# A change to a kernel

A Trainium2 kernel in raw Bass. Each change is traced through the code before it is run; then its result is given, and at the end why.

## The inputs

From the reference program:

~~~python
D_MODEL = 1024
BATCH = 1
SEQ = 256
DEPTH = 2
N_MIXERS = 2
N_POOL_LAYERS = (DEPTH + 1) // 2
N_MOBA_LAYERS = DEPTH // 2
POOL_WINDOWS = (2, 4, 8, 16)
N_POOL_GROUPS = len(POOL_WINDOWS)
POOL_GROUP = D_MODEL // N_POOL_GROUPS
HEAD_DIM = 64
N_HEADS = D_MODEL // HEAD_DIM
MOBA_BLOCK = 256
MOBA_TOPK = 3
Q_CHUNK = 128
NUM_BUCKETS = 32
MAX_DISTANCE = 1024
D_FF = 4 * D_MODEL
EPS = 1e-6
DEPTH_2 = 1
D_CONV = 1024
CONV_K = 31
D_RNN = 1280
LRU_HEADS = 16
LRU_BLOCK = D_RNN // LRU_HEADS
LRU_CONV_K = 4
LRU_C = 8.0
D_FF_2 = ((int(math.ceil(8 * D_MODEL / 3)) + 255) // 256) * 256
IN_SPLITS = (2 * D_CONV, D_RNN, D_RNN, D_MODEL, D_MODEL)
D_IN = sum(IN_SPLITS)
_drawn_inputs = setup_inputs
def setup_inputs(seed=0):
    out = dict(first_inputs(seed))
    for name, value in second_inputs(seed + 1).items():
        if name != "x":
            out[name + "_2"] = value
    return out
def setup_inputs(seed=0):
    import zlib
    import numpy as np
    out = dict(_drawn_inputs(seed))
    spreads = {}
    factors = {'norm_mix': 7.384,
     'norm_mlp': 3.835,
     'pool_scale': 3.608,
     'norm1_g_2': 4.959,
     'b_in_2': 3.388,
     'conv_dw_b_2': 12.495,
     'conv_ln_g_2': 142.965,
     'conv_ln_b_2': 132.477,
     'conv_b_out_2': 92.867,
     'lru_conv_b_2': 12.586,
     'lru_ba_2': 55.546,
     'lru_bx_2': 46.045,
     'norm2_g_2': 17.816,
     'norm_f_g_2': 23.239}
    for name, (base, spread) in spreads.items():
        noise = np.random.default_rng([zlib.crc32(name.encode()), seed]).standard_normal(out[name].shape)
        drawn = base * np.exp(spread * noise) if base else spread * noise
        out[name] = __import__('jax').numpy.asarray(drawn.astype(out[name].dtype))
    for name, factor in factors.items():
        out[name] = (out[name] * factor).astype(out[name].dtype)
    return out
~~~

## The kernel

This version passes the check below. Parts that the changes do not touch are left out, as marked.

~~~python
from contextlib import ExitStack, contextmanager
import math
import numpy as np
import concourse.bass as bass
from concourse import mybir
ALU = mybir.AluOpType
ACT = mybir.ActivationFunctionType
AX = mybir.AxisListType
F32 = mybir.dt.float32
F32R = mybir.dt.float32r
P = 128
SEQ = 256
D = 1024
DC = D // P
FFC = 4 * D // P
RC = 1280 // P
F2C = 2816 // P
# ... lines 18 to 21 left out
UT = 8
PAIR = 2 * UT * P
RAW = 4
HL = 4
LINE, HALF = 128, 16
ROW = 288
HI_LEAD = 4
LO_LEAD = 3
PHASES = [("pool", 2, 8), ("up0", 32, 32), ("down0", 32, 8), ("qkv", 24, 24), ("o", 8, 8),
          ("up1", 32, 32), ("down1", 32, 8), ("glu", 16, 16), ("rx", 10, 10), ("rg", 10, 10),
# ... lines 32 to 37 stand in the diff
def _phases():
    units = tiles = by_vector = by_scalar = 0
    for name, u, t in PHASES:
        U0[name], B0[name], T0[name], A0[name] = units, tiles, by_vector, by_scalar
        if name == "glu":
            NATIVE.update(range(units + GLU_SPLIT, units + u))
        if name in WHOLE:
            NATIVE.update(range(units, units + u))
# ... lines 46 to 51 left out
N_UNITS = _phases()
N_PAIRS = N_UNITS // 2
def slot_user(u):
    return max(n for n in range(u) if n not in NATIVE and n % HL == u % HL)
def splits(u):
    return u + 1 - sum(n <= u for n in NATIVE)
def count_of(name, i, j):
    if isinstance(i, int):
        return splits(U0[name] + 8 * i + j)
    return 8 * i + splits(U0[name] + j)
# ... lines 62 to 67 left out
LRU_TILES, LAST_TILES = second_half(RC), second_half(F2C)
LRU_UNIT, LAST_UNIT = ({m: len(t) // UT + max(n for n, mk in enumerate(t) if mk[0] == m) // UT for m in range(4, 8)}
                       for t in (LRU_TILES, LAST_TILES))
W2_DONE = {11: (0, 1), 12: (2, 3)}
W2_DONE.update({min(LAST_UNIT[m] + 1, 21): (m,) for m in range(4, 8)})
# ... lines 73 to 107 left out
ROWS = 4
# ... lines 109 to 112 left out
ROW_COUNT = [ROWS if g is None else len(kinds) for kinds, g in BATCHES]
# ... lines 114 to 117 left out
def rows_of(b):
    kinds, g = BATCHES[b]
    return [(kinds, p) for p in range(ROWS)] if g is None else [(8 * kind, g) for kind in kinds]
DOTS = [(base, p) for p in range(4) for base in (8 * G2, 48 + 8 * SC1, 48 + 8 * SH1)] + [(48 + 8 * G2, p) for p in range(4)]
DOTS_AT = {("down0", 8 * p + at): 3 * p + n for p in range(4) for n, at in enumerate((1, 2, 5))}
DOTS_AT.update({("down1", 8 * p): 12 + p for p in range(4)})
# ... lines 124 to 129 left out
def build(nc, weights, w_mod, w_dots, c_row, x_in, vectors, rel_bias, buckets, inv_count, identity, out):
    scratch = nc.dram_tensor("bias_by_distance", [HEADS, 384], F32, kind="Internal").ap()
    with ExitStack() as ctx:
        def sb(name, shape, dt=F32, where=ctx):
            return where.enter_context(nc.sbuf_tensor(name, shape, dt))
        def sem(name):
            return ctx.enter_context(nc.semaphore(name))
        def half_line(name, where=ctx):
            where.enter_context(nc.sbuf_tensor(f"{name}_half_line", [P, HALF], F32, align_bytes=LINE))
        raw = sb("raw", [P, RAW, PAIR])
        w_hi = ctx.enter_context(nc.sbuf_tensor("w_hi", [P, HL, UT * P], F32R, align_bytes=LINE))
        w_lo = sb("w_lo", [P, HL, UT * P], F32R)
# ... lines 142 to 150 left out
        modv = sb("modv", [P, 96])
# ... lines 152 to 173 left out
        with ExitStack() as part:
# ... lines 175 to 181 left out
            rbx = sb("rbx", [33, HEADS], F32, part)
            bkt = sb("bkt", [33, 384], F32, part)
            bydist = sb("bydist", [HEADS, 384], F32, part)
            half_line("pool", part)
            pool_w_hi = sb("pool_w_hi", [P, 2, UT * P], F32R, part)
            pool_w_lo = sb("pool_w_lo", [P, 2, UT * P], F32R, part)
            pool_hi = sb("pool_hi", [P, DC, SEQ], F32R, part)
# ... lines 189 to 196 stand in the diff
            vT = sb("vT", [P, 2, SEQ], F32, part)
            vtok = sb("vtok", [P, 2, SEQ], F32, part)
            toep = sb("toep", [P, 2, 2, 384], F32, part)
            logit = sb("logit", [P, 2, 384], F32, part)
            prob = sb("prob", [P, 2, 384], F32, part)
            probn = sb("probn", [P, 2, 384], F32, part)
            pT = sb("pT", [P, 2, 384], F32, part)
# ... lines 204 to 208 left out
        with ExitStack() as part:
# ... lines 210 to 219 left out
            y = sb("y", [P, DC, SEQ], F32, part)
            grg = sb("grg", [P, RC, SEQ], F32, part)
            rt = sb("rt", [P, RC, SEQ], F32, part)
            ig = sb("ig", [P, RC, SEQ], F32, part)
            av = sb("av", [P, RC, SEQ], F32, part)
            sga = sb("sga", [P, DC, SEQ], F32, part)
            h32 = sga
# ... lines 227 to 234 stand in the diff
        banks = four + [s_banks[:, e, :] for e in range(2)] + [ctx.enter_context(nc.psum_tensor(f"bank{b}", [P, 512], F32)) for b in (6, 7)]
        row_banks, col_bank, pool_bank, stat_bank = (banks[4], banks[6]), banks[5], banks[7], banks[6]
        v_bank, t_banks, o_bank = banks[6], (banks[7], banks[6]), banks[3]
        landed = [sem(f"landed{k}") for k in range(RAW)]
        hi_done = sem("hi_done")
# ... lines 240 to 245 stand in the diff
        c_row_in, c_row_act = sem("c_row_in"), sem("c_row_act")
        mod_dots = sem("mod_dots")
        mod_copied = sem("mod_copied")
        mod_cols = sem("mod_cols")
        mod_read = sem("mod_read")
        x_in_s, vec_in, small_in, inv_in = sem("x_in_s"), sem("vec_in"), sem("small_in"), sem("inv_in")
        consts = sem("consts")
# ... lines 253 to 310 left out
        f_silu, f_prod, f_hi_done, f_lo_done = sem("f_silu"), sem("f_prod"), sem("f_hi_done"), sem("f_lo_done")
# ... lines 312 to 314 left out
        def loop_units(eng, name, step, end=None):
            n = PHASES[[p[0] for p in PHASES].index(name)][1] if end is None else end
# ... lines 317 to 326 left out
        def out_bank(name, v):
            if name in ("down0", "down1"):
                return banks[v % 2]
            if name == "qkv":
                return banks[v % 3]
            if name == "w2":
                return banks[v]
            if name == "up0" and v in (4, 5, 6):
                return (banks[5], banks[7], banks[4])[v - 4]
            if name == "lru" and 4 <= v < 7:
                return (banks[4], banks[5], banks[7])[v - 4]
            return banks[(B0[name] + v) % 4]
        def freed(name, v):
            v -= 4
            if v < 0:
                at = [p[0] for p in PHASES].index(name) - 1
                name = PHASES[at][0]
                v += PHASES[at][2]
            if name == "glu" and v >= GLU_SPLIT:
                return u_done, v // 2 + 1
            if name in ACT_READS:
                return act_read, A0[name] + v + 1
            return tile_read, T0[name] + v + 1
        def one(i, k=1):
            return bass.ds(i, k) if not isinstance(i, int) else slice(i, i + k)
        def chunk(t, i, w=SEQ):
            return t[:, one(i), 0:w].rearrange("p a n -> p (a n)")
        def reverse(t):
            step, count = t.ap[0]
            return bass.AP(t.tensor, t.offset + P - 1, [[step, count], [P, 2], [-1, P]])
        block = ctx.enter_context(nc.Block())
        @block.sync
        def _(sp):
            sp.dma_start(x[:], x_in).then_inc(x_in_s, 16)
            sp.dma_start(vec[:], vectors).then_inc(vec_in, 16)
            def piece(q):
# ... lines 363 to 369 left out
                src = w_mod if kind == "rows" else w_dots
                sp.dma_start(mod_raw[:, s, :], src[one(n)].rearrange("a p n -> p (a n)")).then_inc(mod_in[s], 16)
            def pair(p, s, base=0):
                if not isinstance(p, int):
                    sp.wait_ge(lo_done, 2 * (p - RAW) + 2 - base)
                elif p >= RAW and 2 * (p - RAW) in NATIVE:
                    sp.wait_ge(pe_units, 2 * (p - RAW) + 2)
# ... lines 377 to 386 left out
            sp.dma_start(invc[:], bass.AP(inv_count.tensor, 0, [[0, P], [SEQ, 4], [1, 16]])).then_inc(inv_in, 16)
# ... lines 388 to 398 left out
            def pair_and_pieces(p):
                pair(p, p % RAW)
                if p == 9:
                    sp.dma_start(c_all[:], bass.AP(c_row.tensor, 0, [[0, P], [1, D]])).then_inc(c_row_in, 16)
                for q in pieces_after(p):
                    piece(q)
            for p in range(3, U0["qkv"] // 2):
                pair_and_pieces(p)
            def toeplitz(a):
                if a >= 2:
                    sp.wait_ge(logit_done, a - 1)
                for seg, base in ((slice(0, 128), 128), (slice(128, 384), 0)):
                    src = bass.AP(scratch.tensor, base + 2 * 384 * a,
                                  [[1, P], [384, 2], [1, seg.stop - seg.start]])
                    sp.dma_start(toep[:, a % 2, :, seg], src).then_inc(toep_in[a % 2], 16)
            sp.wait_ge(bias_out, 16)
            p0 = U0["qkv"] // 2
            for n in range(12):
                pair_and_pieces(p0 + n)
                if n == 3:
                    sp.wait_ge(pe_units, U0["qkv"])
# ... lines 420 to 425 left out
            loops = (U0["glu"] // 2 - p0) // RAW
# ... lines 427 to 441 left out
        def _(pool):
# ... lines 443 to 450 left out
            pool.wait_ge(pe_units, U0["glu"])
            nc.gpsimd.memset(rx[:, :, 0:RTAPS - 1], 0.0).then_inc(pads, 1)
            nc.gpsimd.memset(u[:, :, 0:TAPS - 1], 0.0).then_inc(pads, 1)
        @block.tensor
        def _(pe):
            def product(dst, slot, s, r_hi, r_lo, start, stop, w=(w_hi, w_lo)):
                by_high(dst, slot, s, r_hi, r_lo, start, w)
                return by_low(dst, slot, s, r_hi, stop, w)
            def by_high(dst, slot, s, r_hi, r_lo, start, w=(w_hi, w_lo)):
# ... lines 460 to 465 stand in the diff
            def high_ready(name, i, j):
                pe.wait_ge(hi_done, count_of(name, i, j))
            def low_ready(name, i, j):
                pe.wait_ge(lo_done, count_of(name, i, j))
            def unit_ready(name, i, j):
                high_ready(name, i, j)
                low_ready(name, i, j)
            def row(b, r):
# ... lines 474 to 480 left out
                for k in range(DC):
                    c = k % 4
                    mm = pe.matmul(row_bank[32 * c:32 * c + 32, 0:SEQ], cz[:, k, 31 - r:63 - r],
                                   mod_raw[:, n % SLOTS, SEQ * k:SEQ * (k + 1)], start=r == 0 and k < 4,
                                   stop=r == ROW_COUNT[b] - 1 and k >= 4, tile_position=(0, 32 * c), skip_group_check=True)
                mm.then_inc(mod_rows, 1)
# ... lines 487 to 489 left out
            def cols(b):
# ... lines 491 to 493 left out
                for half in range(2):
                    mm = pe.matmul(col_bank[:, ROWS * half:ROWS * half + ROWS], mod_row[:, b % 2, half * P:(half + 1) * P],
                                   pick[:], start=True, stop=True)
                mm.then_inc(mod_cols, 1)
# ... lines 498 to 502 left out
            def stats(ready, src, at=0, dst=stat_bank):
                pe.wait_ge(*ready)
                pe.matmul(dst[:, at:at + SEQ], ones[:], src[:], start=True, stop=True).then_inc(stat_mm, 1)
            pe.wait_ge(consts, 8)
            pe.wait_ge(c_act, 1)
            def pool_group(g):
                unit_ready("pool", 0, g // 2)
                pe.wait_ge(pool_in, g + 1)
                if g:
                    pe.wait_ge(tile_read, 2 * g)
                for m in (2 * g, 2 * g + 1):
                    for kk in range(2):
                        mm = product(pool_bank[:, SEQ * (m % 2):SEQ * (m % 2 + 1)], g // 2, 2 * (m % 4) + kk, pool_hi[:, 2 * g + kk, :],
                                     pool_lo[:, 2 * g + kk, :], kk == 0, kk == 1, (pool_w_hi, pool_w_lo))
                mm.then_inc(pool_mm, 1)
            def early(g, units=range(4)):
                pe.wait_ge(shift_done, g + 1)
                for j in units:
                    unit_ready("up0", 0, j)
                    for k in (2 * g, 2 * g + 1):
                        pe.wait_ge(xg_lo_done, k + 1)
                        mm = product(out_bank("up0", j)[:, 0:SEQ + 2], (U0["up0"] + j) % HL, k, xg_hi[:, k, 0:SEQ + 2],
                                     xg_lo[:, k, 0:SEQ + 2], k == 0, k == DC - 1)
                    if j == 0 and g in (0, 2):
                        mm.then_inc(pe_units, 1)
                    if g == 3:
                        mm.then_inc(pe_units, 1)
# ... lines 530 to 536 left out
            pe.matmul(banks[0][0:HEADS, 0:384], rbx[:], bkt[:], start=True, stop=True).then_inc(bias_mm, 1)
# ... lines 538 to 573 left out
            def whole(name, i, j, r_hi, r_lo, n, ready=None):
                high_ready(name, i, j)
                if name == "qkv":
                    pe.wait_ge(tile_read, T0[name] + 8 * i + j - 2)
                elif name == "up0" and i == 0 and j in (4, 5, 6):
                    pe.wait_ge(*((mod_read, HEAD), (tile_read, T0["up0"]), (mod_copied, HEAD))[j - 4])
                elif name in ("rx", "conv", "mix") or name == "glu" and 8 * i + j >= 4:
                    pe.wait_ge(*freed(name, 8 * i + j))
                else:
                    pe.wait_ge(tile_read, 8 * i + (T0[name] + j - 3))
                dst = out_bank(name, 8 * i + j if name in ("up0", "qkv") else j)
                for k in range(DC):
                    if j == 0 and ready is not None:
                        pe.wait_ge(ready[0], ready[1] + k + 1)
                    by_high(dst[:, 0:n], (U0[name] + j) % HL, k, r_hi[:, k, 0:n], r_lo[:, k, 0:n], k == 0)
                low_ready(name, i, j)
                for k in range(DC):
                    mm = by_low(dst[:, 0:n], (U0[name] + j) % HL, k, r_hi[:, k, 0:n], k == DC - 1)
                mm.then_inc(pe_units, 1)
            def down(name, i, j):
                high_ready(name, i, j)
                base = 0 if name == "down0" else 32
                dst = out_bank(name, j // 4)
                if j % 4 == 0:
                    pe.wait_ge(tile_read, 2 * i + (T0[name] + j // 4 - 1))
                for s in range(UT):
# ... lines 600 to 606 stand in the diff
                    mm = by_low(dst[:, 0:SEQ], (U0[name] + j) % HL, s, hid_hi[:, k, :], k == FFC - 1)
                mm.then_inc(pe_units, 1)
                if name == "down0":
                    mod_work(name, 8 * i + j)
            def first_down(name):
                pe.wait_ge(tile_read, T0[name])
                if name == "down0":
# ... lines 614 to 617 left out
            def up_phase(name):
                pe.wait_ge(tile_read, T0[name])
                sums = (acc_done, 8 if name == "up0" else 26)
                pe.wait_ge(shift_done, 4 if name == "up0" else 6)
                def step(i, j):
                    whole(name, i, j, xg_hi, xg_lo, SEQ + 2, (xg_lo_done, 0 if name == "up0" else 16))
                    if isinstance(i, int):
# ... lines 625 to 635 left out
            first_down("down0")
            def scores(a):
# ... lines 638 to 645 left out
                for e, r in enumerate(heads):
                    mm = pe.matmul(s_banks[:, e, 128:384], qT[r, a % 2, 128:256], kT[r, a % 2, :], start=True, stop=True)
                mm.then_inc(score_done, 1)
# ... lines 649 to 656 left out
            def turn(a):
# ... lines 658 to 660 left out
                for e in range(2):
                    if e == 1:
                        pe.wait_ge(vt_copied, a + 1)
                    for b in range(3):
                        mm = pe.transpose(t_banks[e][:, b * P:(b + 1) * P], probn[:, e, b * P:(b + 1) * P], ident[:])
                    mm.then_inc(pt_done, 1)
            def weigh(a):
# ... lines 668 to 670 left out
                for e in range(2):
                    dst = o_bank[64 * e:64 * e + 64, :]
                    pe.matmul(dst[:, 0:256], vtok[:, a % 2, 64 * e:64 * e + 64], pT[:, e, 0:256], start=True, stop=False,
                              skip_group_check=True)
                    mm = pe.matmul(dst[:, 128:256], vtok[:, a % 2, 128 + 64 * e:192 + 64 * e], pT[:, e, 256:384],
                                   start=False, stop=True, skip_group_check=True)
                mm.then_inc(pv_done, 1)
            def o_part(j, chunks):
                unit_ready("o", 0, j)
                pe.wait_ge(tile_read, T0["o"] + max(0, j - 3))
                for k in chunks:
                    pe.wait_ge(o_lo_done, k + 1)
                    mm = product(out_bank("o", j)[:, 0:SEQ], (U0["o"] + j) % HL, k, o_hi[:, k, :], o_lo[:, k, :], k == 0, k == DC - 1)
                    if k == DC - 1:
                        mm.then_inc(pe_units, 1)
            pe.wait_ge(tile_read, T0["qkv"])
# ... lines 687 to 717 left out
            first_down("down1")
            def native(name, v, src):
                at = U0[name] + v
                slot = (at // 2) % RAW
                pe.wait_ge(landed[slot], 16 * (at // 8 + 1))
                pe.wait_ge(*freed(name, v))
                for k in range(DC):
                    mm = pe.matmul(out_bank(name, v)[:, 0:SEQ], raw[:, slot, ((at % 2) * UT + k) * P:((at % 2) * UT + k + 1) * P],
                                   src[:, k, 0:SEQ], start=k == 0, stop=k == DC - 1)
                mm.then_inc(pe_units, 1)
            pe.wait_ge(tile_read, T0["glu"])
# ... lines 729 to 743 left out
            for n, (m, which, k, start, stop) in enumerate(GATES):
# ... lines 745 to 747 left out
                if start:
                    pe.wait_ge(act_lo_done, max(gate_tiles()[m]) + 1)
                    pe.wait_ge(*freed("gates", g))
                mm = product(out_bank("gates", g)[:, 0:SEQ], (U0["gates"] + w) % HL, s, act_hi[:, k, :], act_lo[:, k, :],
                             start, stop)
                g += stop
                if n == len(GATES) - 1 or GATE_AT[n + 1][1] == 0:
                    mm.then_inc(pe_units, 1)
# ... lines 756 to 759 left out
            def lru(v):
                at, q = U0["lru"] + v, v % 5
                slot = (at // 2) % RAW
                pe.wait_ge(landed[slot], 16 * (at // 8 + 1))
                if v < 5:
                    pe.wait_ge(hb_done, q + 1)
                for s in range(UT):
                    m, k = (s % 4, 2 * q + s // 4) if v < 5 else LRU_TILES[UT * q + s]
                    if k == 0 and (m < 4 or m == 7):
                        pe.wait_ge(*freed("lru", m))
# ... lines 770 to 776 stand in the diff
                    k, m = 2 * r + s // 4, 4 * h + s % 4
# ... lines 778 to 789 stand in the diff
                if v == 2:
                    stats((stat_in, 2), acc2)
                if v == 5:
                    stats((stat_in, 3), acc2)
            for j in range(8):
                whole("conv", 0, j, xg_hi, xg_lo, SEQ, (ln_lo, 0))
            for j in range(8):
                whole("mix", 0, j, act_hi, act_lo, SEQ, (act_lo_done, RC))
            for j in range(8):
                whole("ffn", 0, j, xg_hi, xg_lo, SEQ, (xg_lo_done, 32))
                if j == 0:
                    stats((acc_done, 44), acc)
            with pe.Fori(1, 5) as i:
                for j in range(8):
                    whole("ffn", i, j, xg_hi, xg_lo, SEQ)
# ... lines 805 to 816 stand in the diff
                    mm = by_low(banks[m][:, 0:SEQ], (U0["w2"] + v) % HL, s, f_hi[:, k, :], k == F2C - 1)
                mm.then_inc(pe_units, 1)
            stats((acc_done, 53), acc, dst=banks[0])
        @block.scalar
        def _(act):
            def split(name, i, j):
                at = U0[name] + j + HI_LEAD
                if isinstance(i, int) and (8 * i + at >= N_UNITS or 8 * i + at in NATIVE):
                    return
                slot = (at // 2) % RAW
                act.wait_ge(landed[slot], 16 * i + 16 * (at // 8 + 1))
                if not isinstance(i, int):
                    act.wait_ge(pe_units, 8 * i + at - HL + 1)
                elif 8 * i + at >= U0["up0"] + HL:
                    act.wait_ge(pe_units, slot_user(8 * i + at) + 1)
                act.activation(pool_w_hi[:, at, :] if name == "pool" and at < 2 else w_hi[:, at % HL, :], raw[:, slot, (at % 2) * UT * P:(at % 2 + 1) * UT * P],
# ... lines 833 to 858 left out
            def modulated(g, b):
                act.wait_ge(xr_done, g + 1)
                act.wait_ge(gain_done, b + 1)
                for m in (2 * g, 2 * g + 1):
                    act.activation(h_pad[:, m, 16:], h_pad[:, m, 16:], ACT.Identity, bias=modv[:, 8 * SH1 + m:8 * SH1 + m + 1],
                                   scale=gain[:, 0, m:m + 1]).then_inc(h_done, 1)
            def high_square(g, b):
                act.wait_ge(gain_done, b + 1)
                for m in (2 * g, 2 * g + 1):
                    act.wait_ge(tile_read, m + 1)
# ... lines 869 to 896 left out
            def res_square(name, n, i, j, gains, m_end=None):
                m = 2 * i + j
                act.wait_ge(tile_read, 2 * i + (T0[name] + j + 1))
                if name == "down0":
                    act.wait_ge(gain_done, HEAD + 1 + m // 2)
                if gains is not None:
                    act.activation(chunk(xg_hi, m), chunk(x, m), ACT.Copy, scale=gains(m)).then_inc(xg_hi_done, 1)
                if name == "down1":
                    act.activation(sq[:, 0, :], chunk(x, m), ACT.Square)
                    act.activation(sq[:, 1, :], chunk(x, m), ACT.Square, scale=col_at("norm_final", m)).then_inc(sq_done, 1)
                else:
                    act.activation(sq[:, j % 2, :], chunk(x, m), ACT.Square).then_inc(sq_done, 1)
            def col_at(name, m):
                return vec[:, bass.ds(m + VEC[name], 1)] if not isinstance(m, int) else col(name, m)
            def gain_at(n):
                return lambda m: gain[:, n, one(m)]
            def up(name, i, j):
                act.wait_ge(tile_read, 8 * i + (T0[name] + j + 1))
# ... lines 915 to 918 left out
                if isinstance(i, int):
# ... lines 920 to 938 left out
            def down(name, i, j, n, gains):
                if j % 4 == 3:
                    res_square(name, n, i, j // 4, gains)
                if name == "down0":
# ... lines 943 to 945 left out
            for v in range(32):
                down("down0", v // 8, v % 8, 1, gain_at(2))
# ... lines 948 to 961 left out
            def projected(j, part):
                v = 3 * j + part
                act.wait_ge(tile_read, T0["qkv"] + v + 1)
# ... lines 965 to 997 left out
            loop_units(act, "down1", lambda i, j: down("down1", i, j, 3, lambda m: gain1[:, one(m)]))
            def activate(name, n, k, dst, func, b):
                act.wait_ge(tile_read, T0[name] + n + 1)
                act.activation(dst, ab[:, n % 2, 0:SEQ], func, bias=col("b_in", b)).then_inc(z_done, 1)
            def activate_psum(name, n, dst, func, b):
                act.wait_ge(pe_units, U0[name] + n + 1)
                act.activation(dst, out_bank(name, n)[:, 0:SEQ], func, bias=col("b_in", b)).then_inc(act_read, 1)
# ... lines 1005 to 1015 left out
            for v in range(16):
# ... lines 1017 to 1023 left out
                if v % 2 == 1:
                    if m >= 2:
                        act.wait_ge(u_done, m - 1)
                    if v < GLU_SPLIT:
                        act.wait_ge(tile_read, T0["glu"] + v + 1)
                        src = ab[:, 1, 0:SEQ]
                    else:
                        act.wait_ge(pe_units, U0["glu"] + v + 1)
                        src = out_bank("glu", v)[:, 0:SEQ]
                    act.activation(sq[:, m % 2, :], src, ACT.Sigmoid, bias=col("b_in", v)).then_inc(z_done, 1)
# ... lines 1034 to 1046 left out
            act.wait_ge(pe_units, U0["rg"])
# ... lines 1048 to 1057 left out
            for v in range(GATE_UNITS):
                while g < 20 and GATE_DONE[g] == v:
                    m, which = g // 2, g % 2
                    act.wait_ge(pe_units, U0["gates"] + v + 1)
                    act.activation((rt, ig)[which][:, m, :], out_bank("gates", g)[:, 0:SEQ], ACT.Sigmoid,
# ... lines 1063 to 1069 left out
            act.wait_ge(pe_units, U0["gb"])
# ... lines 1071 to 1103 left out
            def ffn(i, j):
                if j % 2 == 0:
                    act.wait_ge(tile_read, 8 * i + (T0["ffn"] + j + 1))
# ... lines 1107 to 1118 left out
            for v in range(22):
                for m in W2_DONE.get(v, ()):
                    res_square("w2", 5, 0, m, None)
                split("w2", v // 8, v % 8)
            root(9)
        @block.vector
        def _(ve):
# ... lines 1126 to 1130 left out
            def split(name, i, j):
                at = U0[name] + j + LO_LEAD
                if isinstance(i, int) and (8 * i + at >= N_UNITS or 8 * i + at in NATIVE):
                    return
                slot = (at // 2) % RAW
                ve.wait_ge(hi_done, count_of(name, i, j + LO_LEAD))
                hi, lo = (pool_w_hi[:, at, :], pool_w_lo[:, at, :]) if name == "pool" and at < 2 else (w_hi[:, at % HL, :], w_lo[:, at % HL, :])
                ve.tensor_tensor(lo, raw[:, slot, (at % 2) * UT * P:(at % 2 + 1) * UT * P], hi.bitcast(F32), ALU.subtract).then_inc(lo_done, 1)
            def rsqrt(n, dst, first=True):
# ... lines 1140 to 1142 left out
                link(ve.tensor_scalar(newt[:, 0, :], newt[:, 0, :], -0.5, 1.5, ALU.mult, ALU.add))
                link(ve.tensor_tensor(dst, newt[:, 1, :], newt[:, 0, :], ALU.mult))
            def variance(n, nv, src):
                ve.wait_ge(stat_mm, n)
                ve.tensor_scalar(var[:], src[:, 0:SEQ], 1.0 / D, EPS, ALU.mult, ALU.add).then_inc(var_done, 1)
            def norm(n, nv, dst, src=stat_bank):
                variance(n, nv, src)
                rsqrt(nv, dst)
            def over_chunks(t):
                return t.rearrange("p c t -> p t c")
            def mod_group(b):
                kinds, g = BATCHES[b]
                n = ROW_COUNT[b]
                def of(t, at=0):
                    if g is None:
# ... lines 1158 to 1160 left out
                src = col_bank[:, 0:8].rearrange("p (h r) -> p r h", h=2)[:, 0:n, :]
                ve.tensor_tensor(of(modv), src, of(vec, VEC["b_mod"]), ALU.add).then_inc(mod_read, 1)
# ... lines 1163 to 1168 left out
            def dots(d):
# ... lines 1170 to 1174 left out
                for half in range(2):
                    w = mod_raw[:, n % SLOTS, half * D:(half + 1) * D]
                    ve.tensor_tensor_reduce(w, w, c_all[:], 1.0, col("b_mod", at + half), ALU.mult, ALU.add,
                                            accum_out=modv[:, at + half:at + half + 1]).then_inc(mod_dots, 1)
                ve.wait_ge(mod_dots, 2 * d + 2)
                if base == 48 + 8 * SC1:
                    ve.scalar_tensor_tensor(gain[:, 2, 2 * p:2 * p + 2], modv[:, at:at + 2], 1.0, col("norm_mix", 8 + 2 * p, 2), ALU.add,
                                            ALU.mult).then_inc(gain_done, 1)
                    ve.wait_ge(gain_done, HEAD + 1 + p)
            def make_gain(n, sc, norm_col):
                ve.scalar_tensor_tensor(gain[:, n, :], modv[:, sc:sc + DC], 1.0, norm_col, ALU.add, ALU.mult).then_inc(gain_done, 1)
            def shift(at, m=0, n=DC):
                src = modv[:, at + m:at + m + n].rearrange("p (c a) -> p c a", a=1).broadcast_to((P, n, 2))
                hi, lo = (t[:, m:m + n, SEQ:SEQ + 2] for t in (xg_hi, xg_lo))
                link(ve.tensor_copy(hi, src))
                ve.tensor_tensor(lo, src, hi.bitcast(F32), ALU.subtract).then_inc(shift_done, 1)
            def softplus():
                ve.wait_ge(c_act, 3)
                link(ve.tensor_scalar(sp[:, 2, :], sp[:, 1, :], 2.0, None, ALU.add))
# ... lines 1194 to 1196 left out
                link(ve.tensor_scalar(sp[:, 4, :], sp[:, 3, :], 1.0 / 17, 1.0 / 15, ALU.mult, ALU.add))
                for k in (13, 11, 9, 7, 5, 3, 1):
                    link(ve.tensor_tensor(sp[:, 4, :], sp[:, 4, :], sp[:, 3, :], ALU.mult))
                    link(ve.tensor_scalar(sp[:, 4, :], sp[:, 4, :], 1.0 / k, None, ALU.add))
                link(ve.scalar_tensor_tensor(sp[:, 5, :], sp[:, 4, :], 2.0, sp[:, 2, :], ALU.mult, ALU.mult))
                link(ve.tensor_scalar(sp[:, 4, :], col("lam", 0, RC), -1.0, 0.0, ALU.mult, ALU.max))
                link(ve.tensor_tensor(sp[:, 5, :], sp[:, 5, :], sp[:, 4, :], ALU.add))
# ... lines 1204 to 1206 left out
            ve.tensor_reduce(acc[:], over_chunks(h_pad[:, :, 16:]), AX.X, ALU.add).then_inc(stat_in, 1)
# ... lines 1208 to 1214 left out
            def pool_gain(g, b):
                mod_group(b)
                c = slice(2 * g, 2 * g + 2)
                ve.scalar_tensor_tensor(gain[:, 0, c], modv[:, 8 * SC1 + 2 * g:8 * SC1 + 2 * g + 2], 1.0, col("norm_mix", 2 * g, 2), ALU.add,
                                        ALU.mult).then_inc(gain_done, 1)
                link(ve.tensor_tensor(gate0[:, c], modv[:, 8 * G1 + 2 * g:8 * G1 + 2 * g + 2], col("pool_scale", 2 * g, 2), ALU.mult))
            W, EDGE = slice(16, 16 + SEQ), slice(16, 32)
            def pool_means(g):
# ... lines 1223 to 1226 left out
                src = h
                for n, t in enumerate(sums):
                    step = 1 << n
                    link(ve.tensor_tensor(t[:, :, W], src[:, :, W], src[:, :, 16 - step:16 - step + SEQ], ALU.add))
                    src = t
                inner = slice(32, 16 + SEQ)
                ve.scalar_tensor_tensor(src[:, :, inner], src[:, :, inner], 1.0 / WINDOWS[g], h[:, :, inner], ALU.mult, ALU.subtract)
                link(ve.tensor_tensor(src[:, :, EDGE], src[:, :, EDGE], invc[:, g:g + 1, :].broadcast_to((P, 2, 16)), ALU.mult))
                link(ve.tensor_tensor(src[:, :, EDGE], src[:, :, EDGE], h[:, :, EDGE], ALU.subtract))
                link(ve.tensor_copy(pool_hi[:, c, :], src[:, :, W]))
                ve.tensor_tensor(pool_lo[:, c, :], src[:, :, W], pool_hi[:, c, :].bitcast(F32), ALU.subtract).then_inc(pool_in, 1)
            def pool_residual(g):
                ve.wait_ge(pool_mm, g + 1)
                for m in (2 * g, 2 * g + 1):
                    ve.scalar_tensor_tensor(x[:, m, :], pool_bank[:, SEQ * (m % 2):SEQ * (m % 2 + 1)], gate0[:, m:m + 1], x[:, m, :],
                                            ALU.mult, ALU.add).then_inc(tile_read, 1)
            def operand(g, b):
                mod_group(b)
                c = slice(2 * g, 2 * g + 2)
                ve.scalar_tensor_tensor(gain[:, 1, c], modv[:, 8 * SC2 + 2 * g:8 * SC2 + 2 * g + 2], 1.0, col("norm_mlp", 2 * g, 2), ALU.add,
# ... lines 1247 to 1253 left out
                for m in (2 * g, 2 * g + 1):
                    ve.wait_ge(sq_done, m + 1)
                    if m:
                        ve.wait_ge(acc_done, m)
                        ve.tensor_tensor(acc[:], acc[:], sq[:, m % 2, :], ALU.add).then_inc(acc_done, 1)
# ... lines 1259 to 1262 left out
            ve.tensor_reduce(pick[:], ident[:].rearrange("p (c r) -> p r c", c=4)[:, 0:ROWS, :], AX.X, ALU.add).then_inc(pick_done, 1)
# ... lines 1264 to 1266 left out
            ve.tensor_copy(bydist[:], banks[0][0:HEADS, 0:384]).then_inc(bias_cp, 1)
# ... lines 1268 to 1292 left out
            def evict(name, i, j):
                ve.wait_ge(pe_units, 8 * i + (U0[name] + j + 1))
                src = out_bank(name, 8 * i + j if name == "up0" else j)
                ve.tensor_tensor(ab[:, j % 2, :], src[:, 0:SEQ + 2], rstd[:], ALU.mult).then_inc(tile_read, 1)
            def hidden(name, i, j):
# ... lines 1298 to 1300 left out
                ve.tensor_copy(chunk(hid_hi, t), sb2[:, j % 2, :]).then_inc(hid_hi_done, 1)
                ve.wait_ge(hid_hi_done, 8 * i + (base + j + 1))
                ve.tensor_tensor(chunk(hid_lo, t), sb2[:, j % 2, :], chunk(hid_hi, t).bitcast(F32),
                                 ALU.subtract).then_inc(hid_lo_done, 1)
                if isinstance(i, int):
# ... lines 1306 to 1342 left out
                ve.memset(acc[:], 0.0).then_inc(acc_done, 1)
                if two:
                    ve.memset(acc2[:], 0.0).then_inc(acc2_done, 1)
            def residual(name, i, j, gate):
                m = 2 * i + j
                dst, src = chunk(x, m), out_bank(name, j)[:, 0:SEQ]
                if gate is None:
                    ve.tensor_tensor(dst, src, dst, ALU.add).then_inc(tile_read, 1)
# ... lines 1351 to 1356 stand in the diff
                    ve.wait_ge(xg_hi_done, 2 * i + (8 * n + j + 1))
                    src = xg_hi[:, one(m), 0:SEQ].rearrange("p a n -> p (a n)")
                    dst = xg_lo[:, one(m), 0:SEQ].rearrange("p a n -> p (a n)")
                    ve.scalar_tensor_tensor(dst, chunk(x, m), gains(m), src.bitcast(F32), ALU.mult, ALU.subtract)\
                        .then_inc(xg_lo_done, 1)
                ve.wait_ge(sq_done, 2 * i + (8 * n + j + 1))
                ve.wait_ge(acc_done, 2 * i + (9 * n + j))
                if name == "down1":
                    ve.wait_ge(acc2_done, 2 * i + (j + 1))
                    ve.tensor_tensor(acc2[:], acc2[:], sq[:, 1, :], ALU.add).then_inc(acc2_done, 1)
                ve.tensor_tensor(acc[:], acc[:], sq[:, 0 if name == "down1" else j % 2, :], ALU.add).then_inc(acc_done, 1)
            def down(name, n, i, j, gate, gains):
                mod_work(name, 8 * i + j)
                if name == "down1" and 8 * i + j == 2:
                    softplus()
                if j % 4 < 3:
# ... lines 1373 to 1378 stand in the diff
            up_phase("up0", 2)
            clear(1)
            for v in range(32):
                if v == 30:
                    shift(48 + 8 * SH1)
                down("down0", 1, v // 8, v % 8, 8 * G2, lambda m: gain[:, 2, one(m)])
            def logits(a):
                ve.wait_ge(toep_in[a % 2], 32 * (a // 2 + 1))
                ve.wait_ge(score_done, a + 1)
                ve.scalar_tensor_tensor(logit[:], s_banks[:, :, 0:384], float(HD) ** -0.5, toep[:, a % 2, :, :],
                                        ALU.mult, ALU.add).then_inc(logit_done, 1)
# ... lines 1390 to 1408 left out
            def projected(j, part):
                v = 3 * j + part
                ve.wait_ge(pe_units, U0["qkv"] + v + 1)
                if v >= 2:
                    ve.wait_ge(qkv_done, v - 1)
                ve.tensor_tensor(ab[:, v % 2, :], out_bank("qkv", v)[:, 0:SEQ + 2], rstd[:], ALU.mult).then_inc(tile_read, 1)
# ... lines 1415 to 1437 left out
            for j in range(8):
                ve.wait_ge(pe_units, U0["o"] + j + 1)
# ... lines 1440 to 1446 left out
            for v in range(32):
                down("down1", 3, v // 8, v % 8, 48 + 8 * G2, lambda m: gain1[:, one(m)])
            def scaled(name, v, w=SEQ):
                ve.wait_ge(pe_units, U0[name] + v + 1)
                ve.tensor_tensor(ab[:, v % 2, 0:SEQ], out_bank(name, v)[:, 0:SEQ], rstd[:, 0:SEQ], ALU.mult).then_inc(tile_read, 1)
            def recurrent_conv(m):
                ve.wait_ge(rtap_done, m + 1)
                t = newt[:, m % 2, :]
                for k in (1, 2):
                    link(ve.scalar_tensor_tensor(t, rx[:, m, k:k + SEQ], col("rw", RC * k + m), t, ALU.mult, ALU.add))
                ve.scalar_tensor_tensor(rx[:, m, 3:3 + SEQ], rx[:, m, 3:3 + SEQ], col("rw", RC * 3 + m), t, ALU.mult, ALU.add)\
                    .then_inc(xb_done, 1)
            def low(n, m, src, ready):
                ve.wait_ge(*ready)
                ve.wait_ge(act_hi_done, n + 1)
                ve.tensor_tensor(act_lo[:, m, :], src, act_hi[:, m, :].bitcast(F32), ALU.subtract).then_inc(act_lo_done, 1)
            def xb_low(m):
                low(m, m, rx[:, m, 3:3 + SEQ], (xb_done, m + 1))
            def taps(n0, n1):
                for n in range(n0, min(n1, LAST_TAPS)):
# ... lines 1467 to 1472 left out
                    ve.scalar_tensor_tensor(y[:, m, :], u[:, m, k:k + SEQ], col("dw_w", DC * k + m), y[:, m, :], ALU.mult, ALU.add)\
# ... lines 1474 to 1478 left out
            for v in range(16):
                m = v // 2
                if v == 0:
                    ve.wait_ge(stat_mm, 6)
                    link(ve.tensor_scalar(acc2[:], stat_bank[:, 0:SEQ], 1.0 / D, EPS, ALU.mult, ALU.add))
                    link(ve.tensor_scalar(newt[:, 1, :], acc2[:], EPS, None, ALU.mult))
                    ve.scalar_tensor_tensor(var[:], stat_bank[:, SEQ:2 * SEQ], 1.0 / D, newt[:, 1, :], ALU.mult, ALU.add)\
# ... lines 1486 to 1500 left out
                if v % 2 == 1:
# ... lines 1502 to 1504 left out
                    src = ab[:, 0, 0:SEQ] if v < GLU_SPLIT else out_bank("glu", v - 1)[:, 0:SEQ]
                    ve.scalar_tensor_tensor(u[:, m, TAPS - 1:], src, col("b_in", v - 1), sq[:, m % 2, :],
                                            ALU.add, ALU.mult).then_inc(u_done, 1)
# ... lines 1508 to 1525 left out
            def recurrence(m):
                link(ve.tensor_tensor_scan(rt[:, m, :], av[:, m, :], ig[:, m, :], 0.0, ALU.mult, ALU.add))
                if m % 2 == 1:
                    ve.tensor_tensor(rt[:, m - 1:m + 1, :], rt[:, m - 1:m + 1, :], grg[:, m - 1:m + 1, :], ALU.mult).then_inc(hb_done, 1)
            for v in range(16):
# ... lines 1531 to 1533 left out
                if v == MULT_AT:
                    ve.wait_ge(decay_done, 2 * RC)
                    ve.scalar_tensor_tensor(rt[:], a2[:], 1.0, rt[:], ALU.add, ALU.mult).then_inc(mult2_done, 1)
# ... lines 1537 to 1546 left out
            def gated(m):
                ve.wait_ge(pe_units, U0["lru"] + (5 if m < 4 else LRU_UNIT[m] + 1))
                if m == 0:
                    ve.wait_ge(act_read, A0["ga"] + 8)
                ve.tensor_tensor(sgb[:, m, :], out_bank("lru", m)[:, 0:SEQ], sgb[:, m, :], ALU.mult).then_inc(tile_read, 1)
# ... lines 1552 to 1558 left out
            ve.tensor_reduce(acc2[:], over_chunks(y[:]), AX.X, ALU.add).then_inc(stat_in, 1)
# ... lines 1560 to 1566 left out
            ve.tensor_reduce(acc2[:], over_chunks(u[:, :, 0:SEQ]), AX.X, ALU.add).then_inc(stat_in, 1)
# ... lines 1568 to 1587 left out
            for m in range(8):
                ve.wait_ge(pe_units, U0["conv"] + m + 1)
                ve.scalar_tensor_tensor(sga[:, m, :], out_bank("conv", m)[:, 0:SEQ], col("cb", m), sga[:, m, :], ALU.add,
                                        ALU.mult).then_inc(tile_read, 1)
# ... lines 1592 to 1595 left out
                ve.wait_ge(tile_read, T0["conv"] + m + 1)
                ve.tensor_tensor(sga[:, m, :], sga[:, m, :], sgb[:, m, :], ALU.add).then_inc(m_done, 1)
            low(RC + 7, 7, sga[:, 7, :], (m_done, 8))
            clear(4)
            for m in range(8):
                ve.wait_ge(pe_units, U0["mix"] + m + 1)
# ... lines 1602 to 1606 left out
            def ffn(i, j):
                t = 8 * i + (T0["ffn"] + j + 1)
                ve.wait_ge(pe_units, 8 * i + (U0["ffn"] + j + 1))
                ve.tensor_tensor(ab[:, j % 2, 0:SEQ], out_bank("ffn", j)[:, 0:SEQ], rstd[:, 0:SEQ], ALU.mult).then_inc(tile_read, 1)
                split("ffn", i, j)
                if j % 2 == 1:
                    m, b = 4 * i + j // 2, (j // 2) % 2
                    ve.wait_ge(tile_read, t)
# ... lines 1615 to 1617 left out
                    ve.tensor_copy(chunk(f_hi, m), newt[:, b, :]).then_inc(f_hi_done, 1)
                    ve.wait_ge(f_hi_done, m + 1)
                    ve.tensor_tensor(chunk(f_lo, m), newt[:, b, :], chunk(f_hi, m).bitcast(F32), ALU.subtract).then_inc(f_lo_done, 1)
            norm(9, 8, rstd[:, 0:SEQ])
            for j in range(8):
                ffn(0, j)
            with ve.Fori(1, 5) as i:
                for j in range(8):
                    ffn(i, j)
            for j in range(4):
                ffn(5, j)
            clear(5)
            for v in range(22):
# ... lines 1631 to 1636 stand in the diff
            for m in range(DC):
                ve.scalar_tensor_tensor(yout[:, m, :], x[:, m, :], col("norm_f", m), rstd[:, 0:SEQ], ALU.mult, ALU.mult)\
                    .then_inc(yout_done, 1)
def bucket_table():
    t = np.zeros((33, 384), np.float32)
    for c in range(384):
        if c > 255:
# ... lines 1644 to 1657 left out
def stream(inputs):
# ... lines 1659 to 1664 left out
    def by_output(w, order=None):
        t = tiles_of(w)
        for m in (range(t.shape[1]) if order is None else order):
# ... lines 1668 to 1705 left out
    for m in range(F2C):
# ... lines 1707 to 1710 left out
    assert len(units) == N_UNITS
    return np.stack(units).reshape(N_PAIRS, 2, P, UT * P).transpose(0, 2, 1, 3).reshape(N_PAIRS, P, PAIR)
def layouts(inputs):
# ... lines 1714 to 1730 left out
    vectors = np.concatenate([b_in[:, order] if a is None else columns(np.asarray(a)) for _, a in parts], axis=1)
# ... lines 1732 to 1755 left out
~~~

## The check

Each version is built for the chip and then run in the instruction-level simulator with its race detector on. The run must end, and the outputs must be finite and agree with the reference within bounds. A version can fail by a data race, a semaphore race, a deadlock, NaN or inf, wrong values, a read of memory that it has not written, or a refusal by the build. The simulator fills memory that was never written with NaN and refuses most reads of bytes that still belong to an earlier tile. The race detector takes semaphore waits and drains, with what follows from them, as order. Queue order serves between TensorE's matmuls and transposes, except in the row-tile case below; on another engine it does not order a compute instruction's write after an earlier compute instruction's read, whatever the distance. It also counts as data races, when nothing orders them, two engines on one PSUM bank and 32-partition quadrant, reads included; two matmuls from different row tiles of one tiling mode into one bank and quadrant; and two Pool instructions in which different Q7 cores both read or both write the same 16 partitions, the cores being counted from each operand's start partition. A wait on an engine's compute instruction covers its earlier compute instructions. Most reads of SBUF or PSUM bytes last written under another tensor's name are refused, padding included.

## Change 1, to the kernel above

~~~diff
--- before.py
+++ after.py
@@ -32,6 +32,7 @@
           ("gates", 8, 20), ("gb", 8, 8), ("ga", 8, 8), ("lru", 10, 8), ("conv", 8, 8),
           ("mix", 8, 8), ("ffn", 44, 44), ("w2", 22, 8)]
 GLU_SPLIT = 8
+HIGH0 = {"down0": 0, "down1": 8, "w2": 16}
 WHOLE = ("rg", "gb", "ga", "lru")
 ACT_READS = ("rg", "gates", "gb", "ga")
 U0, B0, T0, A0, NATIVE = {}, {}, {}, {}, set()
@@ -189,8 +190,8 @@
             pool_lo = sb("pool_lo", [P, DC, SEQ], F32R, part)
         with ExitStack() as part:
             half_line("hid", part)
-            hid_hi = sb("hid_hi", [P, FFC, SEQ], F32R, part)
-            hid_lo = sb("hid_lo", [P, FFC, SEQ], F32R, part)
+            hid = sb("hid", [P, 2, FFC, SEQ], F32R, part)
+            hid_hi, hid_lo = hid[:, 0], hid[:, 1]
         with ExitStack() as part:
             qT = sb("qT", [P, 2, SEQ], F32, part)
             kT = sb("kT", [P, 2, SEQ], F32, part)
@@ -227,8 +228,8 @@
             sgb = sb("sgb", [P, DC, SEQ], F32, part)
         with ExitStack() as part:
             half_line("f", part)
-            f_hi = sb("f_hi", [P, F2C, SEQ], F32R, part)
-            f_lo = sb("f_lo", [P, F2C, SEQ], F32R, part)
+            f = sb("f", [P, 2, F2C, SEQ], F32R, part)
+            f_hi, f_lo = f[:, 0], f[:, 1]
             yout = sb("yout", [P, DC, SEQ], F32, part)
         four = [ctx.enter_context(nc.psum_tensor(f"bank{b}", [P, 512], F32)) for b in range(4)]
         s_banks = ctx.enter_context(nc.psum_tensor("s_banks", [P, 2, 512], F32))
@@ -240,6 +241,7 @@
         lo_done = sem("lo_done")
         pe_units = sem("pe_units")
         tile_read = sem("tile_read")
+        high_read = sem("high_read")
         mod_in = [sem(f"mod_in{k}") for k in range(SLOTS)]
         mod_rows = sem("mod_rows")
         pick_done = sem("pick_done")
@@ -460,6 +462,9 @@
                 hi = w[0][:, slot, s * P:(s + 1) * P]
                 pe.matmul(dst, hi, r_hi, start=start, stop=False, skip_group_check=True)
                 pe.matmul(dst, hi, r_lo, start=False, stop=False, skip_group_check=True)
+            def by_high_wide(bank, slot, s, both, start):
+                pe.matmul(bank.rearrange("p (a n) -> p a n", a=2), w_hi[:, slot, s * P:(s + 1) * P], both, start=start, stop=False,
+                          skip_group_check=True)
             def by_low(dst, slot, s, r_hi, stop, w=(w_hi, w_lo)):
                 lo = w[1][:, slot, s * P:(s + 1) * P]
                 return pe.matmul(dst, lo, r_hi, start=False, stop=stop, skip_group_check=True)
@@ -600,7 +605,7 @@
                     k = 8 * (j % 4) + s
                     if j < 4:
                         pe.wait_ge(hid_lo_done, base + k + 1)
-                    by_high(dst[:, 0:SEQ], (U0[name] + j) % HL, s, hid_hi[:, k, :], hid_lo[:, k, :], k == 0)
+                    by_high_wide(dst, (U0[name] + j) % HL, s, hid[:, :, k, :], k == 0)
                 low_ready(name, i, j)
                 for s in range(UT):
                     k = 8 * (j % 4) + s
@@ -770,7 +775,7 @@
                     mm = pe.matmul(out_bank("lru", m)[:, 0:SEQ], raw[:, slot, ((at % 2) * UT + s) * P:((at % 2) * UT + s + 1) * P],
                                    rt[:, k, :], start=k == 0, stop=k == RC - 1, skip_group_check=True)
                 mm.then_inc(pe_units, 1)
-            def halves(name, v, per, r_hi, r_lo, ready):
+            def halves(name, v, per, both, ready):
                 h, r = v // per, v % per
                 high_ready(name, v // 8, v % 8)
                 for s in range(UT):
@@ -778,12 +783,12 @@
                     if h == 0 and s % 4 == 0:
                         pe.wait_ge(ready[0], ready[1] + k + 1)
                     if r == 0 and s < 4:
-                        pe.wait_ge(*((tile_read, T0[name]) if name == "w2" else freed(name, m)))
-                    by_high(out_bank(name, m)[:, 0:SEQ], (U0[name] + v) % HL, s, r_hi[:, k, :], r_lo[:, k, :], k == 0)
+                        pe.wait_ge(tile_read, T0[name])
+                    by_high_wide(banks[m], (U0[name] + v) % HL, s, both[:, :, k, :], k == 0)
                 low_ready(name, v // 8, v % 8)
                 for s in range(UT):
                     k, m = 2 * r + s // 4, 4 * h + s % 4
-                    mm = by_low(out_bank(name, m)[:, 0:SEQ], (U0[name] + v) % HL, s, r_hi[:, k, :], k == 2 * per - 1)
+                    mm = by_low(banks[m][:, 0:SEQ], (U0[name] + v) % HL, s, both[:, 0, k, :], k == 2 * per - 1)
                 mm.then_inc(pe_units, 1)
             for v in range(10):
                 lru(v)
@@ -805,12 +810,12 @@
             for j in range(4):
                 whole("ffn", 5, j, xg_hi, xg_lo, SEQ)
             for v in range(11):
-                halves("w2", v, 11, f_hi, f_lo, (f_lo_done, 0))
+                halves("w2", v, 11, f, (f_lo_done, 0))
             for v in range(11, 22):
                 high_ready("w2", 0, v)
                 for s in range(UT):
                     m, k = LAST_TILES[UT * (v - 11) + s]
-                    by_high(banks[m][:, 0:SEQ], (U0["w2"] + v) % HL, s, f_hi[:, k, :], f_lo[:, k, :], k == 0)
+                    by_high_wide(banks[m], (U0["w2"] + v) % HL, s, f[:, :, k, :], k == 0)
                 low_ready("w2", 0, v)
                 for s in range(UT):
                     m, k = LAST_TILES[UT * (v - 11) + s]
@@ -1351,6 +1356,14 @@
                 else:
                     g = modv[:, gate + m:gate + m + 1] if isinstance(m, int) else modv[:, bass.ds(m + gate, 1)]
                     ve.scalar_tensor_tensor(dst, src, g, dst, ALU.mult, ALU.add).then_inc(tile_read, 1)
+            def high_residual(name, i, j, gate):
+                m = 2 * i + j
+                dst, src = chunk(x, m), (banks[j] if name == "w2" else out_bank(name, j))[:, SEQ:2 * SEQ]
+                if gate is None:
+                    ve.tensor_tensor(dst, src, dst, ALU.add).then_inc(high_read, 1)
+                else:
+                    g = modv[:, gate + m:gate + m + 1] if isinstance(m, int) else modv[:, bass.ds(m + gate, 1)]
+                    ve.scalar_tensor_tensor(dst, src, g, dst, ALU.mult, ALU.add).then_inc(high_read, 1)
             def finish(name, n, i, j, gains):
                 m = 2 * i + j
                 if gains is not None:
@@ -1373,6 +1386,8 @@
                     split(name, i, j)
                 else:
                     ve.wait_ge(pe_units, 8 * i + (U0[name] + j + 1))
+                    high_residual(name, i, j // 4, gate)
+                    ve.wait_ge(high_read, 2 * i + (HIGH0[name] + j // 4 + 1))
                     residual(name, i, j // 4, gate)
                     split(name, i, j)
                     finish(name, n, i, j // 4, gains)
@@ -1631,6 +1646,8 @@
                 split("w2", v // 8, v % 8)
                 for m in W2_DONE.get(v, ()):
                     ve.wait_ge(pe_units, U0["w2"] + (11 if m < 4 else LAST_UNIT[m] + 1))
+                    high_residual("w2", 0, m, None)
+                    ve.wait_ge(high_read, HIGH0["w2"] + m + 1)
                     residual("w2", 0, m, None)
                     finish("w2", 5, 0, m, None)
             norm(10, 9, rstd[:, 0:SEQ], banks[0])
~~~

### Trace

1. Hunks in order.
- `HIGH0` gives bases 0, 8 and 16 for a new counter.
- `hid_hi`/`hid_lo` become views of one `hid` [128, 2, 32, 256] F32R tensor.
- `f_hi`/`f_lo` become views of one `f` [128, 2, 22, 256] tensor.
- A semaphore `high_read` is added.
- `by_high_wide` issues one matmul over a whole bank.
- `down` on TensorE uses it with `hid[:, :, k, :]`.
- `halves` takes `both`, waits `tile_read >= T0[name]`, and addresses `banks[m]`.
- The w2 calls pass `f`, and the units 11 to 21 use the wide form.
- `high_residual` is added on VectorE, with a `high_read` wait, before `residual` in `down` and in the w2 loop.

2. Space and layout. `hid` is 2·32·256·4 = 65536 bytes per partition, which is the two old tensors' sum. `f` is 2·22·256·4 = 45056 bytes, again the same sum. The half-line pads stay in front and both halves are multiples of 128 bytes, so offsets do not move. One more semaphore is used; the total cannot be formed from the printed lines.

3. Names and views. Could bytes now be read under a name other than the one written? Writers are `ve.tensor_copy(chunk(hid_hi, t), ...)` and `ve.tensor_tensor(chunk(hid_lo, t), ...)`, and both go through views of `hid`. Readers are `hid[:, :, k, :]` and `hid_hi[:, k, :]` on TensorE and `chunk(hid_hi, t)` in VectorE's subtract, also `hid`. The same holds for `f`. `chunk` slices dim 1 of a three-dim view, which `hid[:, 0]` supplies because an integer index drops its dimension, as in `s_banks[:, e, :]`. A run-time index in `chunk` only adds an offset to the view's base. This closes.

4. Legality of the wide matmul. The output is a bank of 512 fp32 viewed as [128, 2, 256]: 2 KiB, exactly one bank, one contiguous run. The moving operand is [128, 2, 256], 512 elements, with a step of 8192 elements in `hid` and 5632 in `f`. The Trainium skill's TensorE page puts the moving maximum at 128×512 for all dtypes. The steps are later than dim 0, stay within the tensor's own row and fit a 16-bit field. Both operands are F32R. `bank.rearrange` is called on a bank that may be the tensor itself, as `four` holds, or an AP, as `s_banks[:, e, :]` is; rearranging a tensor directly is a documented form. No refusal follows from these lines.

5. Accumulation flags. At `k == 0` the wide matmul has `start=True` and writes columns 0 to 511, which clears and sets the bits of the whole bank. For k = 1 to 31 it adds in both halves. `by_low` then writes columns 0 to 255 with `start=False`: the bits are set, so it adds. The upper half never sees `stop=True`; the PSUM page states that `last_mm` behaves as 0, and the calls carry `skip_group_check=True`. No second group opens in the bank: down uses banks 0 and 1, one output tile per bank in turn. The result is hi·hi + lo·hi below and hi·lo above, the same three products as before.

6. Operand readiness. Does the wide read reach `hid_lo` too early? For j < 4 the line `pe.wait_ge(hid_lo_done, base + k + 1)` precedes it, with k from 0 to 31. The low part is written after `ve.wait_ge(hid_hi_done, ...)`, so both halves of chunk k have landed. For j ≥ 4 and later i the earlier waits cover all 32 chunks. For w2, `ready` is `(f_lo_done, 0)`, waited at s = 0 and 4 for k = 2r and 2r+1; after r = 10 it has reached 22, which covers the units from 11 on. Closed.

7. Bank reuse in down. Tile t = 2i + j//4 uses bank t % 2, and TensorE waits `tile_read >= T0 + t - 1`. For t = 0 `first_down` waits for all tiles of the preceding up phase. For t = 2 the count T0+1 means that tile 0's `residual` completed. The new upper-half read of bank 0 is earlier: `high_residual` increments `high_read`, VectorE waits for it, and only then does `residual` raise `tile_read`. For t = 7 the wait is T0+6, tiles 0 to 5. No read of a reused bank stays open. Meanwhile VectorE reads the bank that TensorE is not writing. After down, `pe.wait_ge(tile_read, T0["qkv"])` covers the last tiles, and `T0["glu"]` does so after down1.

8. Counter values. In down0, i = 0, unit 3: `high_read` goes 0 to 1 and the wait is 0+0+0+1 = 1. The last, i = 3, unit 7, waits 6+0+1+1 = 8. In down1 the first wait is 9, the last 16. In w2, m = 0 waits 17 and m = 7 waits 24. In w2 the order is 0, 1 at v = 11, 2, 3 at v = 12, then 4 to 7, the order that `sq_done` in `finish` also counts by. VectorE alone increments and waits, each wait right behind its increment, so it cannot block, and no other increment can meet it.

9. Hazards on `x`. `high_residual` reads and writes `x` chunk m, then `residual` does so again after the wait, so the read-after-write is ordered by a semaphore, which the Vector page requires. Does ScalarE read the half-updated chunk? `res_square` waits `tile_read >= 2i + T0 + j + 1`, which only `residual` raises. Earlier ScalarE reads of `x` stood before the same `pe_units` wait in the old version, and nothing between that wait and the old write ordered more. Closed.

10. Gate columns. Down0 uses `modv[8*G2 + m]`. `DOTS_AT` puts G2's group p at unit 8p+1, while the tiles 2p and 2p+1 finish at units 8p+3 and 8p+7. `dots` waits `mod_dots >= 2d + 2` on VectorE before that. For down1, p's are at unit 8p of down1, also ahead. The moved read at the same unit is safe. `src` is the one PSUM tensor input; `x` is in SBUF.

11. The w2 banks. For v < 11, h = 0 and m is 0 to 3, the wait is now `tile_read >= T0["w2"]` for all, which the old conditional gave for w2 too. It covers all 44 ffn tiles, hence banks 0 to 3. Banks 4 to 7 begin in units 11 and up: bank 6 last held the ffn statistics, read by `norm(9, ...)` ahead of the ffn evictions on VectorE, and the others held lru results or older ones, read far earlier. Only the upper halves are newly written; their earlier readers, such as `stat_bank[:, SEQ:2 * SEQ]`, lie in glu. `halves` has no other printed caller.

12. Reading w2. Tiles 0 to 3 wait for `U0 + 11` units, when k has reached 21; tiles 4 to 7 wait for `LAST_UNIT[m] + 1`. `second_half` is left out, but each bank's last product is counted by `LAST_UNIT`. The final `stats(..., dst=banks[0])` waits `acc_done` 53, behind every residual, so banks[0] has been read in both halves.

13. Weighing. No fault is met on the printed lines. The riskiest new access is `high_residual`'s read of the upper half of a bank that TensorE will overwrite; `ve.wait_ge(high_read, ...)` ahead of the `tile_read` increment closes it. What remains is builder acceptance of the rearranged bank or of the views. The forecast is a pass.

Verdict before the run: it passes the check (chance of passing: 88 in 100).

### Result

The version passed the check. It also gave the right result on a Trainium2 chip.

## Why change 1 passed

A near version failed with a data race:

~~~text
PsumBankConflict: PSUM bank conflict (core 0): DVE READ(bank0) and the earlier PE WRITE(bank0) both use PSUM bank 0, partitions 0-31, and nothing orders them: the earlier instruction is PE instruction #1161 and engine DVE is only synchronized with PE instructions through #1153.
Prior Instruction I-1990 :  PE Matmult out=[dt.float32@bank0_set:[[512, 128], [1, 256]]] in=[dt.float32r@hid_set+7936:[[16384, 128], [1, 256]], dt.float32r@w_lo_set+1920:[[4096, 128], [1, 128]]] start_tensor_calc=False stop_tensor_calc=True tile_size=(128, 128) tile_position=(0, 0)  update:S[pe_units]++1
[cut]
~~~

From that version to this one (the hunks that bear on the fault; 4 others are left out):

~~~diff
--- before.py
+++ after.py
@@ -607,7 +606,5 @@
                     if j < 4:
                         pe.wait_ge(hid_lo_done, base + k + 1)
-                    mm = by_high_wide(dst, (U0[name] + j) % HL, s, hid[:, :, k, :], k == 0)
-                if j % 4 == 3:
-                    mm.then_inc(pe_high, 1)
+                    by_high_wide(dst, (U0[name] + j) % HL, s, hid[:, :, k, :], k == 0)
                 low_ready(name, i, j)
                 for s in range(UT):
@@ -1391,8 +1386,7 @@
                     split(name, i, j)
                 else:
-                    ve.wait_ge(pe_high, 2 * i + (HIGH0[name] + j // 4 + 1))
+                    ve.wait_ge(pe_units, 8 * i + (U0[name] + j + 1))
                     high_residual(name, i, j // 4, gate)
                     ve.wait_ge(high_read, 2 * i + (HIGH0[name] + j // 4 + 1))
-                    ve.wait_ge(pe_units, 8 * i + (U0[name] + j + 1))
                     residual(name, i, j // 4, gate)
                     split(name, i, j)
~~~

The easiest break is `high_residual`. Issued without a wait on the low products, it reads columns 256 to 511 of a bank while `by_low` may still write columns 0 to 255 of it. Disjoint columns do not help. The check's statement and the message count two engines on one PSUM bank and quadrant as a conflict, and the Trainium skill's PSUM page says such collisions raise an error on the chip.

The printed version keeps `ve.wait_ge(pe_units, 8 * i + (U0[name] + j + 1))` ahead of `high_residual`, and `pe_units` is raised by the last `by_low` of the unit. The w2 loop likewise keeps its `pe_units` wait first.

The near version waited on `pe_high`, raised by the last wide matmul, and took the `pe_units` wait only before `residual`. The message fits. PE #1161 reads `hid_set+7936` (31·256, so k = 31) and `w_lo_set+1920` (slot 1, s = 7), with `update:S[pe_units]++1`: the last low product of a tile. DVE was synchronized only through #1153, eight instructions earlier; #1154 to #1161 are the eight low products. The part of the message shown prints no instruction for the DVE read, but `high_residual` is the only read of the bank between the `pe_high` wait and the `pe_units` wait.

The trace in hindsight. The forecast was right. The real risk closes only in part: step 13 ranks highest the later overwrite of the bank, guarded by `high_read` before `tile_read`, while the near run broke on the read overtaking `by_low` of the same tile. Step 12 gives the `pe_units` waits for w2; for down, steps 9 and 10 mention that wait and its unit but never tie it to the low products.

False: step 11, "their earlier readers ... lie in glu". `logits` reads `s_banks[:, :, 0:384]` and `pool_residual` reads `pool_bank` above column 255, both before glu; the conclusion is unharmed.

Step 8's w2 order "4 to 7" and step 12's tile ends rest on the left-out `second_half`. The pass settles step 13's doubt about the rearranged bank and views.

To carry over. When a read of one part of a PSUM bank is added or moved earlier, check that its wait covers the last matmul into that bank and quadrant, including matmuls that write other columns.
